# A change to a kernel

A Trainium2 kernel in Tile for eight cores. Each change is traced through the code before it is run; then its result is given, and at the end why.

## The inputs

From the reference program:

~~~python
D_MODEL = 1024
BATCH = 1
SEQ = 512
DEPTH = 2
N_MIXERS = 2
EPS = 1e-6
LRU_WIDTH = 1280
LRU_BLOCKS = 10
LRU_BLOCK_W = LRU_WIDTH // LRU_BLOCKS
LRU_CONV = 4
LRU_C = 8.0
N_HEADS = 16
HEAD_DIM = 64
N_KV = 4
GROUP = N_HEADS // N_KV
N_BRANCH = 3
CMP_BLOCK = 32
CMP_STRIDE = 16
CMP_HIDDEN = 256
SEL_BLOCK = 64
N_SELECT = 8
WINDOW = 512
Q_BLOCK = 64
FORCED_BONUS = 1e4
NEG = -1e30
Q_COLS = N_HEADS * HEAD_DIM
KV_COLS = 2 * N_KV * HEAD_DIM
NSA_IN = Q_COLS + N_BRANCH * KV_COLS + N_BRANCH * N_HEADS
D_FF = 3072
FFN_CONV = 3
kernel_name = "hybrid_rglru_nsa_convffn"
~~~

The reference program's inputs, by name, type and shape, before any split over the cores:

~~~text
x: bfloat16 [1, 512, 1024]
lru_norm_g: bfloat16 [1, 1024]
lru_w_in: bfloat16 [1, 1024, 2560]
lru_conv_w: bfloat16 [1, 4, 1280]
lru_conv_b: bfloat16 [1, 1280]
lru_gate_w: bfloat16 [1, 2, 10, 128, 128]
lru_gate_b: bfloat16 [1, 2, 1280]
lru_a_param: bfloat16 [1, 1280]
lru_w_out: bfloat16 [1, 1280, 1024]
nsa_norm_g: bfloat16 [1, 1024]
nsa_w_in: bfloat16 [1, 1024, 2608]
nsa_cmp_pos: bfloat16 [1, 2, 32, 64]
nsa_cmp_w1: bfloat16 [1, 2, 2048, 256]
nsa_cmp_b1: bfloat16 [1, 2, 256]
nsa_cmp_w2: bfloat16 [1, 2, 256, 64]
nsa_w_out: bfloat16 [1, 1024, 1024]
ffn_norm_g: bfloat16 [2, 1024]
ffn_w_in: bfloat16 [2, 1024, 6144]
ffn_conv_w: bfloat16 [2, 3, 3072]
ffn_conv_b: bfloat16 [2, 3072]
ffn_w_out: bfloat16 [2, 3072, 1024]
final_norm_g: bfloat16 [1024]
~~~

## The kernel

This version passes the check below. Parts that the changes do not touch are left out, as marked.

~~~python
from contextlib import ExitStack
import numpy as np
import ml_dtypes
import concourse.bass as bass
import concourse.tile as tile
from concourse import mybir
BF = mybir.dt.bfloat16
F32 = mybir.dt.float32
A = mybir.AluOpType
AF = mybir.ActivationFunctionType
X = mybir.AxisListType.X
GROUPS = [list(range(8))]
ALLC = ("core_a", "core_b", "hbm")
S = 512
N = 256
# ... lines 16 to 29 left out
def _consts():
    ident = np.eye(128, dtype=np.float32)
# ... lines 32 to 53 left out
    return ident.astype(bf16), cb, kaug, caug, np.ascontiguousarray(qaug.reshape(112, S))
def kernel(tc, ins, outs):
    E = mybir.EngineType
    with tc.manual_schedule(engines={E.PE, E.Activation, E.DVE, E.Pool}):
        _body(tc, ins, outs)
def _body(tc, ins, outs):
    nc = tc.nc
    out = outs[0]
# ... lines 62 to 67 stand in the diff
                        nc.inline_tensor(qaugn, name="qan"))
    es = ExitStack()
    W = es.enter_context(tc.sbuf_pool(name="W", bufs=1))
    R = es.enter_context(tc.sbuf_pool(name="R", bufs=1))
    wk = es.enter_context(tc.sbuf_pool(name="wk", bufs=2))
    ps = es.enter_context(tc.psum_pool(name="ps", bufs=1))
    def MM(shape=(128, N), dt=F32, tag="mm", name="mm"):
        return ps.tile(list(shape), dt, tag=tag, bufs=6 if tag == "mm" else 2, name=name)
    identt = W.tile([128, 128], BF, name="identt")
    cb = W.tile([128, 256], BF, name="cb")
    cf = W.tile([128, 257], F32, name="cf")
    ident = identt[:]
    tri, cmask = cb[:, 0:128], cb[:, 128:256].rearrange("p (q b) -> p q b", q=4)
    identf, onesf, valid = cf[:, 0:128], cf[:, 128:256], cf[:, 256:257]
    lwx = W.tile([128, 8, 256], BF, name="lwx")
    lwy = W.tile([128, 8, 256], BF, name="lwy")
    gw = W.tile([128, 2, 2, 128], BF, name="gw")
# ... lines 85 to 90 stand in the diff
    gcol = W.tile([128, 12], F32, name="gcol")
    fcw = W.tile([128, 2, 4, 3], BF, name="fcw")
    fcwf = W.tile([128, 2, 4, 3], F32, name="fcwf")
    apad = W.tile([128, 3, 2 + S], BF, name="apad")
    ru = [[R.tile([128, 8, N], BF, name=f"ru{c}{b}") for b in range(2)] for c in range(2)]
    rh = [[R.tile([128, 8, N], BF, name=f"rh{s}{c}") for c in range(2)] for s in range(3)]
    rs = [[R.tile([128, 8, 2], F32, name=f"rs{s}{c}") for c in range(2)] for s in range(3)]
    rm = [[R.tile([128, 8, N], BF, name=f"rm{c}{i}") for i in range(3)] for c in range(2)]
    ro = [R.tile([128, 8, N], BF, name=f"ro{c}") for c in range(2)]
# ... lines 100 to 110 stand in the diff
            sy.dma_start(out=dst[:, kk * 4:(kk + 1) * 4, :],
                         in_=lwi[0, kk * 512:(kk + 1) * 512, bass.ds(b0 + off, 256)].rearrange("(k p) c -> p k c", p=128))
    sy.dma_start(out=xt[0][:], in_=x[0, 0:128, :])
    sy.dma_start(out=identt[:], in_=id_d[:, :])
    for t in (1, 2, 3):
        sy.dma_start(out=xt[t][:], in_=x[0, t * 128:(t + 1) * 128, :])
    load_lw(lwx, 1280)
    grow = lp.tile([12, 128], BF, name="grow")
# ... lines 119 to 126 stand in the diff
    gp.dma_start(out=grow[10:11], in_=ins["nsa_norm_g"][0:1])
    for g in range(2):
        sy.dma_start(out=gw[:, g], in_=ins["lru_gate_w"][0, g, bass.ds((pid % 5) * 2, 2)].rearrange("b c d -> c b d"))
    load_lw(lwy, 0)
    xo = lp.tile([128, 4, 128], BF, name="xo")
    sy.dma_start(out=xo[:], in_=x[0, :, bass.ds(pid * 128, 128)].rearrange("(t p) c -> p t c", p=128))
    sy.dma_start(out=lwo[:], in_=ins["lru_w_out"][0].rearrange("(b p) d -> p b d", p=128))
    def ffn_loads(l):
        res = []
        for kk in range(4):
            for h in range(2):
                dst = fwi[l][h][:, kk * 2:(kk + 1) * 2, :]
                res.append((dst, ins["ffn_w_in"][l, kk * 256:(kk + 1) * 256, bass.ds(pid * 384 + 3072 * h, 384)].rearrange(
                    "(k p) c -> p k c", p=128), dst[0:1, 0, 0:1]))
        for hh in range(4):
            dst = fwo[l][:, hh * 2:hh * 2 + 2]
            res.append((dst.rearrange("p r i d -> p r (i d)"),
                        ins["ffn_w_out"][l, hh * 768:(hh + 1) * 768].rearrange("(r p i) d -> p r (i d)", p=128, i=3),
                        dst[0:1, 0, 0, 0:1]))
        return res
    for dst, src, _ in ffn_loads(0):
        sy.dma_start(out=dst, in_=src)
    for l in range(2):
# ... lines 150 to 155 stand in the diff
    def ag(dst, src, pat="R p f -> S p R f"):
        cc = state["cc"]
        sem = cc.sems[state["i"]]
        state["i"] += 1
# ... lines 160 to 166 stand in the diff
        pe.matmul(pw[:], warm[:, 0:128], warm[:], start=True, stop=True)
    ve.memset(onesf, 1.0)
    ve.memset(valid, 1.0)
    ve.memset(valid[0:31], 0.0)
    ve.memset(mhalf[:], -0.5)
    ve.memset(oner[:], 1.0)
    ve.memset(onesb[:], 1.0 / 1024)
    xpad = lp.tile([128, 2, 3 + S], BF, name="xpad")
    ve.memset(xpad[:, :, 0:3], 0.0)
    ve.memset(apad[:, :, 0:2], 0.0)
    hs = lp.tile([128, 2, S], F32, name="hs")
    us = [W.tile([128, 2, N], BF, name=f"us{c}") for c in range(2)]
    xT = [lx.tile([128, 8, N], BF, name=f"xT{c}") for c in range(2)]
    pcol = lp.tile([128, 2, 5], F32, name="pcol")
    sp = lp.tile([128, 2, 3], F32, name="sp")
    cdiag = lp.tile([128, 2, 4, 128], BF, name="cdiag")
    def gain_cols():
        pg = MM([128, 12], BF, tag="aux", name="pg")
        pe.transpose(pg[:, 0:8], grow[0:8, :], ident[0:8, 0:8])
        ve.tensor_copy(gcol[:, 0:8], pg[:, 0:8])
    def gain_cols2():
        pg = MM([128, 12], BF, tag="aux", name="pg")
        pe.transpose(pg[:, 0:11], grow[0:11, :], ident[0:11, 0:11])
        ve.tensor_copy(gcol[:, 8:11], pg[:, 8:11])
    def lru_cols():
        pp = MM([128, 2, 6], BF, tag="aux", name="pp")
        for b in range(2):
            pe.transpose(pp[:, b, 0:5], prow[0:5, b * 128:(b + 1) * 128], ident[0:5, 0:5])
        ve.tensor_copy(pcol[:], pp[:, :, 0:5])
        ap_ = pcol[:, :, 4]
# ... lines 197 to 208 stand in the diff
        pts = [MM([128, 4, N], BF, name="ptx") for _ in range(2)]
        for t in range(2):
            for d in range(8):
                pe.transpose(pts[d // 4][:, d % 4, t * 128:(t + 1) * 128], xt[2 * c + t][:, d * 128:(d + 1) * 128], ident)
        return pts
    def x_ev(c, pts):
        for d in range(4):
# ... lines 216 to 225 stand in the diff
    def diag_bc(rc):
        dgs = []
        for t in range(2):
            dg = wk.tile([128, 128], F32, name="dg", bufs=4)
            ve.tensor_scalar(dg[:], identf, rc[:, t:t + 1], None, A.mult)
            dgs.append(dg)
        return dgs
    def mm_bc(dgs):
        pb = MM(tag="aux", name="pb")
        for t in range(2):
            pe.matmul(pb[:, t * 128:(t + 1) * 128], onesf, dgs[t][:], start=True, stop=True)
        rb = wk.tile([128, N], F32, name="rb")
        sc.activation(rb[:], pb[:], AF.Copy)
        return rb
    def proj(w, c, b):
        p = MM(name="plx")
        for k in range(8):
            pe.matmul(p[:], w[:, k, b * 128:(b + 1) * 128], xT[c][:, k, :], start=(k == 0), stop=(k == 7))
# ... lines 244 to 253 stand in the diff
            ve.tensor_tensor(xpad[:, b, 3 + o:3 + o + N], pxs[b][:], rb[:], A.mult)
    def conv_b(c, b):
        o = c * N
        pc = MM(name="pc")
        for k in range(4):
# ... lines 259 to 265 stand in the diff
            pe.matmul(pgt[:, g, :], gw[:, g, b, :], xc[c][b][:], start=True, stop=False)
            pe.matmul(pgt[:, g, :], brow[0:1, g, b * 128:(b + 1) * 128], oner[:], start=False, stop=True)
        sc.activation(tg[c][:, b], pgt[:], AF.Tanh, scale=0.5)
        ve.tensor_scalar(LLt[c][:, b], tg[c][:, b, 0, :], 1.0, sp[:, b, 2:3], A.add, A.mult)
    def gates2(c):
        a2 = vv[c]
        th = lp.tile([128, 2, N], F32, name="th", bufs=1)
        sc.activation(a2[:], LLt[c][:], AF.Exp, scale=2.0)
        sc.activation(th[:], LLt[c][:], AF.Tanh, scale=-1.0)
        sc.activation(av[c][:], LLt[c][:], AF.Exp)
        for b in range(2):
# ... lines 277 to 364 stand in the diff
        o = c * N
        bt = mus[c]
        ve.tensor_tensor(bt[:], mus[c][:], bx[c][:], A.mult)
# ... lines 368 to 382 stand in the diff
    KT = [late.tile([71, S], BF, name=f"KT{h_}") for h_ in range(2)]
    KC = late.tile([71, 32], BF, name="KC")
    C2 = [late.tile([128, 16 + S], BF, name=f"C2{kv}") for kv in range(2)]
    b1c = late.tile([128, 4], F32, name="b1c")
    V = late.tile([128, 4, 2, 65], BF, name="V")
    gts = late.tile([128, 4, 6], F32, name="gts")
    hbc = late.tile([128, 4, 1], F32, name="hbc")
    HID = late.tile([128, 4, 32], BF, name="HID")
# ... lines 391 to 406 stand in the diff
            sy.dma_start(out=KT[h_][64:71, :], in_=ka_d[7 * h_:7 * h_ + 7, :])
        sy.dma_start(out=KC[64:71, :], in_=ca_d[:, :])
        for kv in range(2):
            sy.dma_start(out=posr[:, kv], in_=ins["nsa_cmp_pos"][0, kv].rearrange("(j i) d -> i j d", j=2))
        sy.dma_start(out=b1r[:], in_=ins["nsa_cmp_b1"][0].rearrange("k (t c) -> (k t) c", c=128))
        sy.dma_start(out=gfb[:], in_=ins["final_norm_g"].rearrange("(o c) -> o c", o=1).to_broadcast([128, 128]))
    def post_h(pout, hprev, hnew, c, st, gi):
        o = c * N
        ve.tensor_tensor(hnew[:, o:o + N], pout[:], hprev[:, o:o + N], A.add)
        hg = wk.tile([128, N], BF, name="hg")
        ve.tensor_scalar(hg[:], hnew[:, o:o + N], gcol[:, gi:gi + 1], None, A.mult)
        ag(rh[st][c][:], hg[:])
        sq = wk.tile([128, N], BF, name="sq")
        sc.activation(sq[:], hnew[:, o:o + N], AF.Square)
        return sq
    def send_ss(sq, c, st):
        pss = MM([128, 2], tag="aux", name="pss")
        for t in range(2):
            pe.matmul(pss[:, t:t + 1], sq[:, t * 128:(t + 1) * 128], onesb[:], start=True, stop=True)
        sss = wk.tile([128, 2], F32, name="sss")
        ve.tensor_scalar(sss[:], pss[:], EPS / 8, None, A.add)
        ag(rs[st][c][:], sss[:])
    def rstd_col(st, c):
        s1 = wk.tile([128, 2], F32, name="s1")
        ve.tensor_reduce(s1[:], rs[st][c][:].rearrange("p r t -> p t r"), X, A.add)
        rc = wk.tile([128, 2], F32, name="rc")
        gp.tensor_tensor(rc[:], s1[:], mhalf[:], A.pow)
        return rc
    def two_chunks(outp, hprev, hnew, st, gi, steps):
        pa = MM(name="po")
        outp[0](pa, 0, outp[1])
        sqa = post_h(pa, hprev, hnew, 0, st, gi)
        load(2)
        pb_ = MM(name="po")
        outp[2](pb_, 0, outp[1] // 2)
# ... lines 442 to 449 stand in the diff
        steps(sqb, rca, dga)
    def lru_out(c):
        def f(p, lo, hi):
            order = [(r, b) for b in range(2) for r in range(5)]
            for n in range(lo, hi):
                r, b = order[n]
# ... lines 456 to 463 left out
    def nsa_out(c):
        def f(p, lo, hi):
            for r in range(lo, hi):
                pe.matmul(p[:], nwo[:, r, :], ro[c][:, r, :], start=(r == 0), stop=(r == 7))
        return f
    def ffn_stage(l, st, hooks, loads=0):
# ... lines 470 to 475 left out
        for c in range(2):
            o = c * N
            src = rh[st][c]
            def mm(hf, i):
                p = MM(name="pf")
# ... lines 481 to 483 left out
            def conv_g(i, p):
# ... lines 485 to 491 left out
                gl = wk.tile([128, N], BF, name="gl", bufs=3)
                sc.activation(gl[:], cv[:], AF.Gelu_apprx_tanh)
                return gl
            def fin(i, p, gl):
                bb = wk.tile([128, N], BF, name="bb")
                ve.tensor_tensor(bb[:], p[:], rb[c][:], A.mult)
                m = wk.tile([128, N], BF, name="m", bufs=4)
                ve.tensor_tensor(m[:], gl[:], bb[:], A.mult)
                ag(rm[c][i][:], m[:])
                load(loads)
# ... lines 502 to 515 left out
            H(c, 4)
            b_2 = mm(1, 2)
            fin(2, b_2, g2)
            H(c, 5)
    def ffn_first(l, st):
        def steps(sqb, rca, dga):
# ... lines 522 to 530 stand in the diff
    fwo[1] = W.tile([128, 8, 3, 128], BF, name="fwo")
    def cmp_prep():
        pb1 = MM([128, 36], BF, tag="aux", name="pb1")
        pe.transpose(pb1[:, 32:36], b1r[:], ident[0:4, 0:4])
        for kv in range(2):
            pe.transpose(pb1[:, kv * 16:kv * 16 + 16], posr[:, kv].rearrange("i j d -> i (j d)"), ident[0:16, 0:16])
# ... lines 537 to 542 stand in the diff
    def p_q(c, rb):
        o = c * N
        pq = MM(name="pq")
        for k in range(8):
            pe.matmul(pq[:], wq[:, k, :], rh[1][c][:, k, :], start=(k == 0), stop=(k == 7))
        return pq
    def e_q(c, pq, rb):
        o = c * N
        for h_ in range(2):
            ve.scalar_tensor_tensor(QT[h_][0:64, o:o + N], pq[64 * h_:64 * h_ + 64, :], 0.125,
                                    rb[64 * h_:64 * h_ + 64, :], A.mult, A.mult)
    def p_k(c, w):
        pk = MM(name="pk")
        for k in range(8):
            pe.matmul(pk[:], w[:, k].rearrange("p b d -> p (b d)"), rh[1][c][:, k, :], start=(k == 0), stop=(k == 7))
        return pk
    def e_k(c, pk, rb):
        o = c * N
        for h_ in range(2):
            ve.tensor_tensor(KT[h_][0:64, o:o + N], pk[64 * h_:64 * h_ + 64, :], rb[64 * h_:64 * h_ + 64, :], A.mult)
    def e_kv0(c, p0, rb):
        o = c * N
        for kv in range(2):
            sl = slice(64 * kv, 64 * kv + 64)
            ve.tensor_tensor(C2[kv][0:64, 16 + o:16 + o + N], p0[sl, :], rb[sl, :], A.mult)
            lo = 16 if c == 0 else 0
            sc.activation(C2[kv][64:128, o + lo:o + N], C2[kv][0:64, o + lo + 16:o + N + 16], AF.Copy)
    def p_v(c, rc):
        for t in range(2):
            qt = 2 * c + t
            pv = MM([128, 134], name="pv")
            for k in range(8):
                pe.matmul(pv[:], rh[1][c][:, k, t * 128:(t + 1) * 128], wv12[:, k, :], start=(k == 0), stop=(k == 7))
            sc.activation(V[:, qt, :, 0:64], pv[:, 0:128].rearrange("p (b d) -> p b d", b=2), AF.Identity,
                          scale=rc[:, t:t + 1])
# ... lines 578 to 583 stand in the diff
    def cmp_mm(c):
        pc = MM([128, 4, 16], tag="aux", name="pcm")
        for kv in range(2):
            for t in range(2):
                for i in range(16):
                    pe.matmul(pc[:, kv * 2 + t, :], w1[kv][:, i, t * 128:(t + 1) * 128],
                              C2[kv][:, 256 * c + i:256 * c + i + 241:16], start=(i == 0), stop=(i == 15),
                              skip_group_check=True)
        return pc
    def cmp_act(c, pc):
        nn, nb0 = (15, 0) if c == 0 else (16, 15)
        if c == 0:
            ve.tensor_tensor(hbc[:, :, 0], pc[:, :, 0], b1c[:], A.add)
        z = wk.tile([128, 4, 16], F32, name="cz")
        z2 = wk.tile([128, 4, 16], F32, name="cz2")
        zz, y = z[:, :, 0:nn], z2[:, :, 0:nn]
        ve.tensor_tensor(zz, pc[:, :, 16 - nn:16], hbc[:].to_broadcast([128, 4, nn]), A.add)
        ve.tensor_tensor(y, zz, zz, A.mult)
        ve.tensor_scalar(y, y, 0.044715, 1.0, A.mult, A.add)
        ve.tensor_tensor(y, y, zz, A.mult)
        sc.activation(y, y, AF.Tanh, scale=0.7978845608028654)
        ve.scalar_tensor_tensor(HID[:, :, nb0:nb0 + nn], y, 1.0, zz, A.add, A.mult)
    def cmp_fin(c):
        nn, nb0 = (15, 0) if c == 0 else (16, 15)
        pkc = MM([64, 32], tag="aux", name="pkc")
        for t in range(2):
            pe.matmul(pkc[:, 0:nn], w2[:, 0, t, :], HID[:, t, nb0:nb0 + nn], start=(t == 0), stop=(t == 1))
        ve.tensor_scalar(KC[0:64, nb0:nb0 + nn], pkc[:, 0:nn], 0.5, None, A.mult)
        nv = nb0 + nn
        pvc = MM([32, 64], tag="aux", name="pvc")
# ... lines 614 to 626 left out
        for br in range(2):
# ... lines 628 to 635 left out
    def u_Sc(qt, hs_=(0, 1)):
        q0, nb = qt * 128, 8 * qt + 7
        scm = MM([128, 2, 32], tag="aux", name="scm")
        for h_ in hs_:
            pe.matmul(scm[:, h_, 0:nb], QT[h_][:, q0:q0 + 128], KC[:, 0:nb], start=True, stop=False, skip_group_check=True)
            pe.matmul(scm[:, h_, 0:nb], ident, cmask[:, qt, 0:nb], start=False, stop=True, skip_group_check=True)
        for h_ in hs_:
            ve.tensor_reduce(units[qt, h_][:, 2:3], scm[:, h_, 0:nb], X, A.max, negate=True)
    def u_M(qt, h_):
        mn = units[qt, h_]
        pm = MM([3, 128], BF, tag="aux", name="pm")
        pe.transpose(pm[:], mn[:], ident)
        sc.activation(QT[h_][64:67, qt * 128:(qt + 1) * 128], pm[:], AF.Copy)
    def u_T(qt, h_):
# ... lines 650 to 657 left out
            tiles = [MM([128, qt + 1, 128], name="st")[:] for _ in range(2)]
        for br in range(2):
# ... lines 660 to 673 left out
    def u_V(qt, h_):
        pT, pC = units[qt, h_]
        nb = 8 * qt + 7
        if h_ == 0:
            pos_[qt] = MM([128, 2, 3, 65], name="po4", tag="mm")
        po = pos_[qt]
        pe.matmul(po[:, h_, 0, :], pC[0:nb, :], VC[qt // 2][0:nb, :], start=True, stop=True, skip_group_check=True)
        for br in range(2):
            for j in range(qt + 1):
                pe.matmul(po[:, h_, 1 + br, :], pT[:, br, j, :], V[:, j, br, :], start=(j == 0), stop=(j == qt),
                          skip_group_check=True)
    def u_comb(qt):
        po = pos_[qt]
        scl = late.tile([128, 2, 3, 1], F32, name="scl", bufs=2)
        ve.reciprocal(scl[:, :, :, 0], po[:, :, :, 64])
        ve.tensor_tensor(scl[:, :, :, 0], scl[:, :, :, 0], gts[:, qt, :].rearrange("p (b h) -> p h b", b=3), A.mult)
        tm = late.tile([128, 2, 3, 64], F32, name="tm", bufs=2)
        ve.tensor_tensor(tm[:], po[:, :, :, 0:64], scl[:].to_broadcast([128, 2, 3, 64]), A.mult)
        oc = late.tile([128, 2, 64], BF, name="oc", bufs=2)
        with nc.allow_low_precision(reason="a sum of three terms, rounded once to bf16"):
            ve.tensor_reduce(oc[:], tm[:].rearrange("p h b d -> p h d b"), X, A.add)
        units["o", qt] = oc
    def u_o(qt):
        pot = MM([128, 128], BF, tag="aux", name="pot")
        pe.transpose(pot[:], units["o", qt][:].rearrange("p h d -> p (h d)"), ident)
        sc.activation(osend[qt // 2][:, (qt % 2) * 128:(qt % 2) * 128 + 128], pot[:], AF.Copy)
    h3 = wk.tile([128, S], F32, name="h")
    nsa = {}
    def nsa_steps(sqb, rca, dga):
        sc.preload_act_table_set("exp_and_others")
        pq = p_q(0, None)
        send_ss(sqb, 1, 1)
        pk = p_k(0, wk12)
        rba = mm_bc(dga)
# ... lines 708 to 789 stand in the diff
    cmp_prep()
    two_chunks((ffn_out(0, 0), 24, ffn_out(0, 1)), h1, h2, 1, 10, nsa_steps)
    h3n = late.tile([128, 4, 128], F32, name="h3n")
    def second_collective():
        cc1.close()
        sh = [t[:] for s in rm for t in s] + [t[:] for s in ru for t in s]
        state["cc"] = es.enter_context(tc.collective(replica_groups=GROUPS, shared_outs=sh, sems=10))
        state["i"] = 0
    def out_b():
        p = MM(name="po")
        nsa_out(1)(p, 0, 8)
        nsa["sq"] = post_h(p, h2, h3, 1, 2, 9)
    def ss_b():
        send_ss(nsa["sq"], 1, 2)
        second_collective()
    def rs_b():
# ... lines 806 to 812 stand in the diff
        pe.transpose(pn[:], h3[:, t * 128:(t + 1) * 128], identf)
# ... lines 814 to 825 stand in the diff
        sa = late.tile([128, 1], F32, name="sa", bufs=2)
        sc.activation(sq[:], hf[:], AF.Square, scale=1.0 / 32, accum_out=sa[:])
        msg = late.tile([128, 65], F32, name="msg", bufs=4)
        ve.tensor_tensor(msg[:].bitcast(BF)[:, 0:128], hf[:], gfb[:], A.mult)
        ve.tensor_scalar(msg[:, 64:65], sa[:], EPS / 8, None, A.add)
        ag(rfin(t)[:].bitcast(F32)[:, :, 0:65], msg[:])
    def fin_recv(t):
        s1 = late.tile([128, 1], F32, name="s1f", bufs=2)
        ve.tensor_reduce(s1[:], rfin(t)[:].bitcast(F32)[:, :, 64], X, A.add)
        rc = late.tile([128, 1], F32, name="rcf", bufs=2)
        gp.tensor_tensor(rc[:], s1[:], mhalf[:, 0:1], A.pow)
# ... lines 837 to 848 stand in the diff
~~~

## The check

Each version is built for the chip and then run in the instruction-level simulator with its race detector on. The run must end, and the outputs must be finite and agree with the reference within bounds. A version can fail by a data race, a semaphore race, a deadlock, NaN or inf, wrong values, a read of memory that it has not written, or a refusal by the build. The simulator fills memory that was never written with NaN and refuses most reads of bytes that still belong to an earlier tile. Tile gives a tile its slot at its first write; tiles of one tag take their slots in the order in which the code first writes them, while other ready work may be reordered; a deadlock over slots is found when the kernel is built. The race detector takes semaphore waits and drains, with what follows from them, as order. Queue order serves between TensorE's matmuls and transposes, except in the row-tile case below; on another engine it does not order a compute instruction's write after an earlier compute instruction's read, whatever the distance. It also counts as data races, when nothing orders them, two engines on one PSUM bank and 32-partition quadrant, reads included; two matmuls from different row tiles of one tiling mode into one bank and quadrant; and two Pool instructions in which different Q7 cores both read or both write the same 16 partitions, the cores being counted from each operand's start partition. A wait on an engine's compute instruction covers its earlier compute instructions. Most reads of SBUF or PSUM bytes last written under another tensor's name are refused, padding included.

## Change 1, to the kernel above

~~~diff
--- before.py
+++ after.py
@@ -62,6 +62,7 @@
     pe, ve, sc, gp, sy = nc.tensor, nc.vector, nc.scalar, nc.gpsimd, nc.sync
     pid = sy.partition_id()
     pidp = gp.partition_id()
+    pida = sc.partition_id()
     idn, cbn, kaugn, caugn, qaugn = _consts()
     id_d, cb_d = nc.inline_tensor(idn, name="idn"), nc.inline_tensor(cbn, name="cbn")
     ka_d, ca_d, qa_d = (nc.inline_tensor(kaugn, name="kan"), nc.inline_tensor(caugn, name="can"),
@@ -85,6 +86,14 @@
     lwo = W.tile([128, 10, 128], BF, name="lwo")
     fwi = [[W.tile([128, 8, 384], BF, name=f"fwi{h}") for h in range(2)], None]
     fwo = [W.tile([128, 8, 3, 128], BF, name="fwo"), None]
+    wq = W.tile([128, 8, 128], BF, name="wq")
+    wk12 = W.tile([128, 8, 2, 64], BF, name="wk12")
+    wkv0 = W.tile([128, 8, 2, 64], BF, name="wkv0")
+    wv12 = W.tile([128, 8, 134], BF, name="wv12")
+    wg48 = W.tile([128, 8, 48], BF, name="wg48")
+    nwo = W.tile([128, 8, 128], BF, name="nwo")
+    w1 = [W.tile([128, 16, 256], BF, name=f"w1{kv}") for kv in range(2)]
+    w2 = W.tile([128, 2, 2, 64], BF, name="w2")
     onesb = W.tile([128, 1], BF, name="onesb")
     oner = W.tile([1, N], BF, name="oner")
     mhalf = W.tile([128, 2], F32, name="mhalf")
@@ -100,11 +109,11 @@
     x = ins["x"]
     L = es.enter_context(ExitStack())
     lp = L.enter_context(tc.sbuf_pool(name="lp", bufs=1))
-    LX = es.enter_context(ExitStack())
-    lx = LX.enter_context(tc.sbuf_pool(name="lx", bufs=1, side="right"))
+    lx = lp
     xt = [lx.tile([128, 1024], BF, name=f"xt{t}") for t in range(4)]
     b0 = (pid % 5) * 256
     b0p = (pidp % 5) * 256
+    b0a = (pida % 5) * 256
     lwi = ins["lru_w_in"]
     def load_lw(dst, off):
         for kk in range(2):
@@ -119,8 +128,8 @@
     prow = lp.tile([5, 256], BF, name="prow")
     brow = lp.tile([1, 3, 256], BF, name="brow")
     sc.dma_start(out=grow[0:8], in_=ins["lru_norm_g"][0].rearrange("(k c) -> k c", k=8))
-    gp.dma_start(out=prow[0:4], in_=ins["lru_conv_w"][0, :, bass.ds(b0p, 256)])
-    gp.dma_start(out=prow[4:5], in_=ins["lru_a_param"][0:1, bass.ds(b0p, 256)])
+    sc.dma_start(out=prow[4:5], in_=ins["lru_a_param"][0:1, bass.ds(b0a, 256)])
+    sc.dma_start(out=prow[0:4], in_=ins["lru_conv_w"][0, :, bass.ds(b0a, 256)])
     gp.dma_start(out=brow[:, 0:2, :], in_=ins["lru_gate_b"][0:1, :, bass.ds(b0p, 256)])
     gp.dma_start(out=brow[:, 2, :], in_=ins["lru_conv_b"][0:1, bass.ds(b0p, 256)])
     gp.dma_start(out=grow[8:10], in_=ins["ffn_norm_g"][:, :])
@@ -150,6 +159,36 @@
         sy.dma_start(out=fcw[:, l, 0:3, :], in_=ins["ffn_conv_w"][l].rearrange("k (p i) -> p k i", i=3))
         sy.dma_start(out=fcw[:, l, 3, :], in_=ins["ffn_conv_b"][l].rearrange("(p i) -> p i", i=3))
     sy.dma_start(out=cb[:], in_=cb_d[:, :])
+    nwr = ins["nsa_w_in"][0].rearrange("(k p) c -> p k c", p=128)
+    g64 = (pid // 2) * 64
+    pend = []
+    def later(dst, src, mark):
+        pend.append((dst, src, mark))
+    def load(n=1):
+        for _ in range(n):
+            if pend:
+                dst, src, mark = pend.pop(0)
+                gp.memset(mark, 0.0)
+                sy.dma_start(out=dst, in_=src)
+    for kk in range(2):
+        later(wq[:, 4 * kk:4 * kk + 4], nwr[:, 4 * kk:4 * kk + 4, bass.ds(pid * 128, 128)], wq[0:1, 4 * kk, 0:1])
+    later(wg48[:], nwr[:, :, 2560:2608], wg48[0:1, 0, 0:1])
+    for br in (1, 2, 0):
+        for kv in range(2):
+            off = 1024 + 512 * br + 256 * kv
+            dst = wkv0[:, :, kv, :] if br == 0 else (wk12[:, :, br - 1, :] if kv == 0 else
+                                                    wv12[:, :, (br - 1) * 64:br * 64])
+            later(dst, nwr[:, :, bass.ds(g64 + off, 64)], dst[0:1, 0, 0:1])
+    for kv in range(2):
+        later(w2[:, kv], ins["nsa_cmp_w2"][0, kv].rearrange("(t p) d -> p t d", p=128), w2[0:1, kv, 0, 0:1])
+        for j in range(2):
+            for ih in range(2):
+                dst = w1[kv][64 * j:64 * j + 64, 8 * ih:8 * ih + 8]
+                later(dst, ins["nsa_cmp_w1"][0, kv, 1024 * j + 512 * ih:1024 * j + 512 * ih + 512].rearrange(
+                    "(i d) h -> d i h", d=64), dst[0:1, 0, 0:1])
+    for r in range(2):
+        dst = nwo[:, 4 * r:4 * r + 4]
+        later(dst, ins["nsa_w_out"][0, 512 * r:512 * r + 512].rearrange("(k p) d -> p k d", p=128), dst[0:1, 0, 0:1])
     shared = [t[:] for s in ru for t in s] + [t[:] for s in rh for t in s] + [t[:] for s in rs for t in s] + \
              [t[:] for s in rm for t in s] + [t[:] for t in ro]
     state = {"i": 0}
@@ -160,7 +199,7 @@
         inc = cc.remote_dma_broadcast_einops(dst, src, remote_sem=sem, repeat=pat)
         cc.wait_inc(sem, inc, acquire=[dst])
     sc.preload_act_table_set("natural_log_exp_and_others")
-    warm = lp.tile([128, 512], BF, name="warm")
+    warm = lp.tile([128, 512], BF, name="warm", tag="th")
     ve.memset(warm[:], 0.0)
     pw = MM([128, 512], name="pw")
     for _ in range(6):
@@ -197,12 +236,15 @@
         ve.scalar_tensor_tensor(sp[:, :, 0], ap_, -1.0, ap_, A.mult, A.max)
         sc.activation(sp[:, :, 1], sp[:, :, 0], AF.Exp, scale=-1.0)
         sc.activation(sp[:, :, 1], sp[:, :, 1], AF.Ln, bias=1.0)
+        for k in range(4):
+            gp.tensor_scalar(cdiag[:, 1, k, :], ident, pcol[:, 1, k:k + 1], None, A.mult)
+    def lru_cols2():
+        ap_ = pcol[:, :, 4]
         ve.tensor_scalar(sp[:, :, 0], ap_, -1.0, 0.0, A.mult, A.max)
         ve.tensor_tensor(sp[:, :, 2], sp[:, :, 0], sp[:, :, 1], A.add)
         ve.tensor_scalar(sp[:, :, 2], sp[:, :, 2], -4.0, None, A.mult)
-        for b in range(2):
-            for k in range(4):
-                (gp if b else ve).tensor_scalar(cdiag[:, b, k, :], ident, pcol[:, b, k:k + 1], None, A.mult)
+        for k in range(4):
+            ve.tensor_scalar(cdiag[:, 0, k, :], ident, pcol[:, 0, k:k + 1], None, A.mult)
     ssx = [lp.tile([128, 2], F32, name=f"ssx{c}") for c in range(2)]
     rcx = [lp.tile([128, 2], F32, name=f"rcx{c}") for c in range(2)]
     def x_tr(c):
@@ -216,10 +258,8 @@
             sc.activation(xT[c][:, d, :], pts[0][:, d, :], AF.Identity, scale=gcol[:, d:d + 1])
             ve.tensor_scalar(xT[c][:, 4 + d, :], pts[1][:, d, :], gcol[:, 4 + d:5 + d], None, A.mult)
     def x_ss(c):
-        sq = lp.tile([128, 1024], BF, name="sq0", tag="sqj", bufs=2)
-        sc.activation(sq[:], xt[2 * c][:], AF.Square, scale=1.0 / 32, accum_out=ssx[c][:, 0:1])
-        sq1 = lp.tile([128, 1024], BF, name="sq1", tag="sqj", bufs=2)
-        ve.scalar_tensor_tensor(sq1[:], xt[2 * c + 1][:], 1.0 / 1024, xt[2 * c + 1][:], A.mult, A.mult,
+        sc.activation(av[0][:].bitcast(BF).rearrange("p b n -> p (b n)"), xt[2 * c][:], AF.Square, scale=1.0 / 32, accum_out=ssx[c][:, 0:1])
+        ve.scalar_tensor_tensor(av[1][:].bitcast(BF).rearrange("p b n -> p (b n)"), xt[2 * c + 1][:], 1.0 / 1024, xt[2 * c + 1][:], A.mult, A.mult,
                                 accum_out=ssx[c][:, 1:2])
         ve.tensor_scalar(ssx[c][:], ssx[c][:], EPS, None, A.add)
         gp.tensor_tensor(rcx[c][:], ssx[c][:], mhalf[:], A.pow)
@@ -244,10 +284,10 @@
         return p
     xc = [[lp.tile([128, N], BF, name=f"xc{c}{b}") for b in range(2)] for c in range(2)]
     tg = [lp.tile([128, 2, 2, N], F32, name=f"tg{c}") for c in range(2)]
-    av = [lp.tile([128, 2, N], F32, name=f"av{c}") for c in range(2)]
+    av = [lp.tile([128, 2, N], F32, name=f"LL{c}") for c in range(2)]
     vv = [lp.tile([128, 2, N], F32, name=f"vv{c}") for c in range(2)]
     bx = [lp.tile([128, 2, N], BF, name=f"bx{c}") for c in range(2)]
-    yb = [lp.tile([128, 2, N], BF, name=f"yb{c}") for c in range(2)]
+    yb = [None, None]
     def x_evac(c, pxs, rb):
         o = c * N
         for b in range(2):
@@ -259,7 +299,7 @@
             pe.matmul(pc[:], cdiag[:, b, k, :], xpad[:, b, o + k:o + k + N], start=(k == 0), stop=False)
         pe.matmul(pc[:], brow[0:1, 2, b * 128:(b + 1) * 128], oner[:], start=False, stop=True)
         sc.activation(xc[c][b][:], pc[:], AF.Copy)
-    LLt = [lp.tile([128, 2, N], F32, name=f"LL{c}") for c in range(2)]
+    LLt = av
     def gate_b(c, b):
         pgt = MM([128, 2, N], name="pgt")
         for g in range(2):
@@ -277,88 +317,67 @@
             ve.scalar_tensor_tensor(bx[c][:, b], tg[c][:, b, 1, :], 1.0, xc[c][b][:], A.add, A.mult)
         ve.scalar_tensor_tensor(vv[c][:], a2[:], 1.0, th[:], A.add, A.mult)
     def y_evac(c, pys, rb):
+        yb[c] = lp.tile([128, 2, N], BF, name=f"yb{c}", tag=f"xt{c}")
         for b in range(2):
             ve.tensor_tensor(yb[c][:, b], pys[b][:], rb[:], A.mult)
     ve.tensor_copy(identf, ident)
-    x_ss(0)
     pts = x_tr(0)
     gain_cols()
+    lru_cols()
+    sc.preload_act_table_set("exp_and_others")
+    x_ss(0)
     ptsb = x_tr(1)
     x_ev(0, pts)
     dga = diag_bc(rcx[0])
-    lru_cols()
-    x_ev(1, ptsb)
     pxs = [proj(lwx, 0, 0)]
     rba = mm_bc(dga)
     pxs.append(proj(lwx, 0, 1))
+    x_ev(1, ptsb)
+    lru_cols2()
     x_evac(0, pxs, rba)
     x_ss(1)
-    sc.preload_act_table_set("exp_and_others")
     conv_b(0, 0)
     pxs = [proj(lwx, 1, 0)]
     conv_b(0, 1)
     gate_b(0, 0)
-    dgb = diag_bc(rcx[1])
     pxs.append(proj(lwx, 1, 1))
     gate_b(0, 1)
+    dgb = diag_bc(rcx[1])
     rbb = mm_bc(dgb)
     x_evac(1, pxs, rbb)
-    pys = [proj(lwy, 0, 0)]
+    pys = [proj(lwy, 0, b) for b in range(2)]
     conv_b(1, 0)
+    y_evac(0, pys, rba)
     conv_b(1, 1)
     gates2(0)
-    pys.append(proj(lwy, 0, 1))
+    yg = lp.tile([128, 2, N], BF, name="yg")
+    gp.tensor_tensor(yg[:], yb[0][:], yb[0][:], A.mult)
+    gp.tensor_scalar(yg[:], yg[:], 0.044715, 1.0, A.mult, A.add)
+    gp.tensor_tensor(yg[:], yg[:], yb[0][:], A.mult)
     gate_b(1, 0)
     gate_b(1, 1)
     pys2 = [proj(lwy, 1, b) for b in range(2)]
-    y_evac(0, pys, rba)
     h = wk.tile([128, S], F32, name="h")
     ph = MM([128, 4, 128], BF, tag="aux", name="ph")
     for t in range(4):
         pe.transpose(ph[:, t, :], xo[:, t, :], ident)
     gates2(1)
+    gyA = lp.tile([128, 2, N], BF, name="gyA", tag="xt2")
+    sc.activation(yg[:], yg[:], AF.Tanh, scale=0.7978845608028654)
     sc.preload_act_table_set("sqrt_and_others")
+    ve.scalar_tensor_tensor(gyA[:], yg[:], 1.0, yb[0][:], A.add, A.mult)
     y_evac(1, pys2, rbb)
     gain_cols2()
-    LX.close()
-    nw = es.enter_context(tc.sbuf_pool(name="nw", bufs=1, side="right"))
-    wq = nw.tile([128, 8, 128], BF, name="wq")
-    wk12 = nw.tile([128, 8, 2, 64], BF, name="wk12")
-    wkv0 = nw.tile([128, 8, 2, 64], BF, name="wkv0")
-    wv12 = nw.tile([128, 8, 134], BF, name="wv12")
-    nwo = nw.tile([128, 8, 128], BF, name="nwo")
-    nwr = ins["nsa_w_in"][0].rearrange("(k p) c -> p k c", p=128)
-    g64 = (pid // 2) * 64
-    pend = []
-    def later(dst, src, mark):
-        pend.append((dst, src, mark))
-    def load(n=1):
-        for _ in range(n):
-            if pend:
-                dst, src, mark = pend.pop(0)
-                ve.memset(mark, 0.0)
-                sy.dma_start(out=dst, in_=src)
-    later(wq[:], nwr[:, :, bass.ds(pid * 128, 128)], wq[0:1, 0, 0:1])
-    for br in (1, 2, 0):
-        for kv in range(2):
-            off = 1024 + 512 * br + 256 * kv
-            dst = wkv0[:, :, kv, :] if br == 0 else (wk12[:, :, br - 1, :] if kv == 0 else
-                                                    wv12[:, :, (br - 1) * 64:br * 64])
-            later(dst, nwr[:, :, bass.ds(g64 + off, 64)], dst[0:1, 0, 0:1])
-    for br in range(3):
-        dst = wv12[:, :, 128 + 2 * br:130 + 2 * br]
-        later(dst, nwr[:, :, bass.ds(pid * 2 + 2560 + 16 * br, 2)], dst[0:1, 0, 0:1])
     mus = []
     for c in range(2):
         mu = vv[c]
-        sc.activation(mu[:], vv[c][:], AF.Sqrt, scale=0.25)
+        sc.activation(mu[:], vv[c][:], AF.Sqrt, scale=0.0625)
         mus.append(mu)
     sc.preload_act_table_set("gelu_apprx_tanh_and_others")
-    gys = []
-    for c in range(2):
-        gy = lp.tile([128, 2, N], BF, name="gy", bufs=2)
-        sc.activation(gy[:], yb[c][:], AF.Gelu_apprx_tanh)
-        gys.append(gy)
+    gyB = lp.tile([128, 2, N], BF, name="gyB", tag="xt3")
+    sc.activation(gyB[:], yb[1][:], AF.Gelu_apprx_tanh)
+    gys = [gyA, gyB]
+    load(2)
     cc1 = es.enter_context(ExitStack())
     state["cc"] = cc1.enter_context(tc.collective(replica_groups=GROUPS, shared_outs=shared, sems=len(shared)))
     for c in range(2):
@@ -368,15 +387,16 @@
         for b in range(2):
             ve.tensor_tensor_scan(hs[:, b, o:o + N], av[c][:, b], bt[:, b],
                                   0.0 if c == 0 else hs[:, b, o - 1:o], A.mult, A.add)
-            ve.tensor_tensor(us[c][:, b, :], hs[:, b, o:o + N], gys[c][:, b], A.mult)
+            if c == 0:
+                ve.tensor_tensor(us[c][:, b, :], hs[:, b, o:o + N], gys[c][:, b], A.mult)
+            else:
+                ve.scalar_tensor_tensor(us[c][:, b, :], hs[:, b, o:o + N], 2.0, gys[c][:, b], A.mult, A.mult)
             ag(ru[c][b][:], us[c][:, b, :])
-    load(2)
+    load(1)
     ve.tensor_copy(fcwf[:], fcw[:])
     ve.tensor_copy(h[:].rearrange("p (t c) -> p t c", t=4), ph[:])
     L.close()
     late = es.enter_context(tc.sbuf_pool(name="late", bufs=1))
-    w1 = [late.tile([128, 16, 256], BF, name=f"w1{kv}") for kv in range(2)]
-    w2 = late.tile([128, 2, 2, 64], BF, name="w2")
     posr = late.tile([16, 2, 2, 64], BF, name="posr")
     b1r = late.tile([4, 128], BF, name="b1r")
     QT = [late.tile([71, S], BF, name=f"QT{h_}") for h_ in range(2)]
@@ -391,16 +411,6 @@
     VC = [late.tile([32, 65], BF, name=f"VC{c}") for c in range(2)]
     osend = [late.tile([128, N], BF, name=f"osend{c}") for c in range(2)]
     gfb = late.tile([128, 128], BF, name="gfb")
-    for kv in range(2):
-        for j in range(2):
-            for ih in range(2):
-                dst = w1[kv][64 * j:64 * j + 64, 8 * ih:8 * ih + 8]
-                later(dst, ins["nsa_cmp_w1"][0, kv, 1024 * j + 512 * ih:1024 * j + 512 * ih + 512].rearrange(
-                    "(i d) h -> d i h", d=64), dst[0:1, 0, 0:1])
-        later(w2[:, kv], ins["nsa_cmp_w2"][0, kv].rearrange("(t p) d -> p t d", p=128), w2[0:1, kv, 0, 0:1])
-    for r in range(2):
-        dst = nwo[:, 4 * r:4 * r + 4]
-        later(dst, ins["nsa_w_out"][0, 512 * r:512 * r + 512].rearrange("(k p) d -> p k d", p=128), dst[0:1, 0, 0:1])
     def late_smalls():
         for h_ in range(2):
             sy.dma_start(out=QT[h_][64:71, :], in_=qa_d[bass.ds(pid * 14 + 7 * h_, 7), :])
@@ -442,8 +452,6 @@
         send_ss(sqa, 0, st)
         outp[2](pb_, outp[1] // 2, outp[1])
         sqb = post_h(pb_, hprev, hnew, 1, st, gi)
-        if st == 0:
-            late_smalls()
         load(2)
         rca = rstd_col(st, 0)
         dga = diag_bc(rca)
@@ -522,9 +530,10 @@
             box = {}
             def rsb():
                 box["dg"] = diag_bc(rstd_col(st, 1))
-            ffn_stage(l, st, {(0, 0): [lambda: send_ss(sqb, 1, st)], (0, 1): [lambda: mm_bc(dga)], (0, 3): [rsb],
+            ffn_stage(l, st, {(0, 0): [lambda: send_ss(sqb, 1, st)], (0, 1): [lambda: mm_bc(dga), rsb],
                               (1, 0): [lambda: mm_bc(box["dg"])]}, loads=2)
         return steps
+    late_smalls()
     h1 = wk.tile([128, S], F32, name="h")
     two_chunks((lru_out(0), 10, lru_out(1)), h, h1, 0, 8, ffn_first(0, 0))
     fwi[1] = [W.tile([128, 8, 384], BF, name=f"fwi{h_}") for h_ in range(2)]
@@ -537,6 +546,8 @@
         ve.tensor_copy(b1c[:], pb1[:, 32:36])
         for kv in range(2):
             ve.tensor_copy(C2[kv][:, 0:16], pb1[:, kv * 16:kv * 16 + 16])
+        for br in range(3):
+            gp.tensor_copy(wv12[:, :, 128 + 2 * br:130 + 2 * br], wg48[:, :, bass.ds(pidp * 2 + 16 * br, 2)])
         gp.memset(V[:, :, :, 64:65], 1.0)
         for c in range(2):
             gp.memset(VC[c][:, 64:65], 1.0)
@@ -578,6 +589,8 @@
             sc.activation(gts[:, qt, :], pv[:, 128:134], AF.Identity, scale=rc[:, t:t + 1])
         g = gts[:, 2 * c:2 * c + 2, :]
         sc.activation(g, g, AF.Tanh, scale=0.5)
+    def gate_fin(c):
+        g = gts[:, 2 * c:2 * c + 2, :]
         ve.tensor_scalar(g, g, 0.5, 0.5, A.mult, A.add)
         if c == 0:
             ve.tensor_scalar(gts[:, 0, 0:2], gts[:, 0, 0:2], valid, None, A.mult)
@@ -708,82 +721,84 @@
         e_q(0, pq, rba)
         p0 = p_k(0, wkv0)
         e_k(0, pk, rba)
+        p_v(0, rca)
         e_kv0(0, p0, rba)
-        p_v(0, rca)
-        pend.extend(ffn_loads(1))
         u_S(0, 0)
         u_S(0, 1)
+        nsa["rcb"] = rstd_col(1, 1)
+        dgb = diag_bc(nsa["rcb"])
+        pend.extend(ffn_loads(1))
+        pq = p_q(1, None)
         pc = cmp_mm(0)
-        rcb = rstd_col(1, 1)
+        rbb = mm_bc(dgb)
         cmp_act(0, pc)
-        dgb = diag_bc(rcb)
+        e_q(1, pq, rbb)
+        pk = p_k(1, wk12)
         u_S(1, 0)
         u_S(1, 1)
-        rbb = mm_bc(dgb)
-        pq = p_q(1, None)
         cmp_fin(0)
+        e_k(1, pk, rbb)
         u_Sc(0)
+        p0 = p_k(1, wkv0)
         u_Sc(1)
-        pk = p_k(1, wk12)
         load(2)
         u_M(0, 0)
         u_M(0, 1)
+        e_kv0(1, p0, rbb)
+        u_T(0, 0)
         u_M(1, 0)
+        u_T(0, 1)
         u_M(1, 1)
-        e_q(1, pq, rbb)
-        u_T(0, 0)
-        u_T(0, 1)
         load(2)
-        p0 = p_k(1, wkv0)
-        e_k(1, pk, rbb)
+        p_v(1, nsa["rcb"])
         u_T(1, 0)
-        u_T(1, 1)
-        e_kv0(1, p0, rbb)
-        load(2)
         u_V(0, 0)
         u_V(0, 1)
+        gate_fin(0)
         u_comb(0)
-        p_v(1, rcb)
+        u_T(1, 1)
+        pc = cmp_mm(1)
         u_V(1, 0)
         u_V(1, 1)
         u_comb(1)
+        u_o(0)
         u_S(2, 0)
-        pc = cmp_mm(1)
-        u_o(0)
+        cmp_act(1, pc)
         u_o(1)
         ag(ro[0][:], osend[0][:])
-        cmp_act(1, pc)
+        load(2)
         u_S(2, 1)
+        gate_fin(1)
         cmp_fin(1)
         u_Sc(2)
-        load(2)
         u_M(2, 0)
         u_M(2, 1)
         u_S(3, 0)
+        u_Sc(3, (0,))
         u_T(2, 0)
-        u_Sc(3, (0,))
+        u_M(3, 0)
         load(2)
-        u_M(3, 0)
         u_T(2, 1)
         u_V(2, 0)
         u_S(3, 1)
         u_Sc(3, (1,))
-        load(2)
         u_T(3, 0)
         u_V(2, 1)
         u_comb(2)
         u_M(3, 1)
+        pa = MM(name="po")
+        nsa_out(0)(pa, 0, 8)
         u_T(3, 1)
+        sqa = post_h(pa, h2, h3, 0, 2, 9)
         u_o(2)
         u_V(3, 0)
-        pa = MM(name="po")
-        nsa_out(0)(pa, 0, 8)
+        send_ss(sqa, 0, 2)
+        load(2)
         u_V(3, 1)
         u_comb(3)
-        sqa = post_h(pa, h2, h3, 0, 2, 9)
         u_o(3)
         ag(ro[1][:], osend[1][:])
-        send_ss(sqa, 0, 2)
+        load(2)
         rca3 = rstd_col(2, 0)
         nsa["dg"] = diag_bc(rca3)
     h2 = wk.tile([128, S], F32, name="h")
@@ -806,7 +821,7 @@
         nsa["dgb"] = diag_bc(rstd_col(2, 1))
     load(99)
     sc.preload_act_table_set("gelu_apprx_tanh_and_others")
-    ffn_stage(1, 2, {(0, 0): [lambda: mm_bc(nsa["dg"])], (0, 1): [out_b], (0, 2): [ss_b], (0, 4): [rs_b],
+    ffn_stage(1, 2, {(0, 0): [lambda: mm_bc(nsa["dg"])], (0, 1): [out_b], (0, 2): [ss_b], (0, 3): [rs_b],
                      (1, 0): [lambda: mm_bc(nsa["dgb"])]})
     for t in range(4):
         pn = MM([128, 128], tag="aux", name="pn")
@@ -814,12 +829,14 @@
         sc.activation(h3n[:, t, :], pn[:], AF.Copy)
     def rfin(t):
         return ru[t // 2][t % 2]
-    def fin_send(t):
+    def fin_mm(t):
         c, o = t // 2, (t % 2) * 128
         po = MM([128, 128], name="pof")
         for n in range(24):
             i, r = n // 8, n % 8
             pe.matmul(po[:], rm[c][i][:, r, o:o + 128], fwo[1][:, r, i, :], start=(n == 0), stop=(n == 23))
+        return po
+    def fin_send(t, po):
         hf = late.tile([128, 128], F32, name="hf", bufs=2)
         ve.tensor_tensor(hf[:], po[:], h3n[:, t, :], A.add)
         sq = late.tile([128, 128], F32, name="sqf", bufs=2)
@@ -837,12 +854,11 @@
         ob = late.tile([128, 8, 128], BF, name="ob", bufs=2)
         ve.tensor_scalar(ob[:], rfin(t)[:, :, 0:128], rc[:], None, A.mult)
         sy.dma_start(out=out[0, t * 128:(t + 1) * 128, :], in_=ob[:].rearrange("p r c -> p (r c)"))
-    fin_send(0)
-    fin_send(1)
-    fin_send(2)
+    for t in range(3):
+        fin_send(t, fin_mm(t))
+    po = fin_mm(3)
     fin_recv(0)
-    fin_send(3)
-    fin_recv(1)
-    fin_recv(2)
-    fin_recv(3)
+    fin_send(3, po)
+    for t in range(1, 4):
+        fin_recv(t)
     es.close()
~~~

### Trace

1. Hunks in order.
   - `pida` gives a partition id on ScalarE.
   - The NSA weights move into pool W, and `wg48` is new there.
   - `lx = lp`.
   - The `prow` loads move to the ScalarE queue.
   - `pend`/`later`/`load` move up, and the mark changes from `ve.memset` to `gp.memset`.
   - `warm` takes tag `th`.
   - `lru_cols` is split, and `cdiag[:,0]` moves to `lru_cols2`.
   - `x_ss` writes its junk into `av` viewed as BF.
   - `av` is named LL and `LLt = av`.
   - `yb`, `gyA`, `gyB` take tags xt0 to xt3, and the chunk 0 gelu is built from tanh.
   - Sqrt scale becomes 0.0625, and `us` for c=1 gains a factor 2.0.
   - `late_smalls` moves earlier.
   - The gate columns of `wv12` are copied on Pool from `wg48`.
   - `gate_fin` is split off, the NSA steps are reordered, and `fin_mm` is split from `fin_send`.

2. Does the chunk 0 arithmetic keep its value? `yg` becomes (0.044715·y²+1)·y, then its tanh; `gyA` = (tanh+1)·y, which is twice gelu. Sqrt of 0.0625·v is half of sqrt of 0.25·v, so `hs` is halved in both chunks and the carry `hs[:, b, o-1:o]` is consistent. For c=0, half times twice is right. For c=1, `2.0` times `gyB` restores it. Values agree.

3. Do the shared tags bite? `yb0` is first written in `y_evac(0)`, after `x_ss(0)` and `x_tr(0)`, the only readers of `xt[0]`. `yb1` follows the readers of `xt[1]` in the same way. `gyA` on xt2 and `gyB` on xt3 come after `x_ss(1)` and `x_tr(1)`. Each tile is written in full before it is read. `warm` is last read by the six warm matmuls, long before `th`.

4. Is `LLt = av` safe? `gates2` reads `LLt` into `a2`, then into `th`, and last runs `sc.activation(av[c][:], LLt[c][:], AF.Exp)` in place, element for element. `x_ss(1)` puts junk there before `gate_b(0, 0)` writes LL. The BF view is 2×512 = 1024 elements, equal to an `xt` row.

5. PSUM slots, tag mm, 6 buffers: pw 1, pts 2 and 3, ptsb 4 and 5, first proj 6. The seventh (proj b=1) takes pw's slot. The eighth (pc) needs pts[0], released by `x_ev(0)`, already emitted. The ninth needs pts[1], the same. The tenth and eleventh need ptsb, released by `x_ev(1)`, emitted before `x_evac(0)`. The twelfth needs `pxs[0]` of chunk 0, which `x_evac(0)` frees. No cycle there. `u_S` stands in omitted lines, so the NSA order cannot be traced fully.

6. Space, bytes per partition while lp is open. W: identt 256, cb 512, cf 1028, lwx and lwy 8192, gw 1024, lwo 2560, fwi 12288, fwo 6144, apad 3084, us 2048, new tiles 28000, small ones about 800: 65936. `fwi[1]` and `fwo[1]` repeat the earlier names and so share slots. R: 16384+24576+384+24576+8192 = 74112. Printed wk: about 16000. lp: about 51700 (xt 8192, xT 8192, tg 8192, hs, av and vv 4096 each, the rest smaller). The sum is about 207750. The Trainium skill's SBUF page gives about 208 KiB usable, 212992. Some wk tiles lie in omitted lines, so the total stays open at roughly 5 KB of slack; nothing printed exceeds it.

7. Is `wg48` loaded before its copy? `pend` starts wq, wq, wg48. `load(2)` after `gyB` and `load(1)` after the scans issue all three, and `cmp_prep` comes after them. Columns `pidp * 2 + 16 * br` of a tile starting at 2560 equal the old `pid * 2 + 2560 + 16 * br`. Both operands are in SBUF, legal for Pool. `p_v(0)` reads 128:134 after the copy. Nothing is read unwritten.

8. Gates: `gate_fin(0)` precedes `u_comb(0)`, and `gate_fin(1)` precedes `u_comb(2)`. The table order also holds: Ln runs under the natural-log set, then exp is preloaded, and the last Tanh of the LRU part runs before the sqrt preload.

9. What does `gp.memset(mark, 0.0)` touch? Most marks start at partition 0. For `w1` with j=1, `dst = w1[kv][64 * j:64 * j + 64, ...]` and the mark is `dst[0:1, 0, 0:1]`, so partition 64. Cores are counted from the operand's start partition, so core 0 writes partitions 64–79 here. A 128-partition Pool write has core 4 there. Formerly this was a VectorE memset, with no such question.

10. Are those marks ordered against full-width Pool writes? Numbering `pend`: 1–2 wq, 3 wg48, 4–9 the k/v parts, 10 w2[0], 11–12 `w1[0]` j=0, 13–14 j=1, 15 w2[1], 16–17 `w1[1]` j=0, 18–19 j=1, 20–21 nwo. Early loads take 1–3, `two_chunks` takes 4–7, and `load(loads)` with loads=2 in each `fin` takes two more. With three `fin` calls per chunk (two of them in omitted lines), the last `fin(2, b_2, g2)` issues 18 and 19, both at partition 64. Next in the Pool stream comes `cmp_prep`: `gp.tensor_copy(wv12[:, :, 128 + 2 * br:130 + 2 * br], ...)` over 128 partitions.

11. What does that copy wait for? It reads `wg48`, whose DMA was entry 3, and it writes columns of `wv12` apart from `w1`. At most it waits for `wv12` DMAs, entries below 10. None of these follows mark 19. The sync queue waits for the mark, but Pool does not wait for that DMA. The Trainium skill's GPSIMD page says consecutive Pool instructions are not a barrier between Q7 cores, so core 4 may begin the copy while core 0 still works on the mark. Different cores then both write partitions 64–79 with no semaphore between, which the check counts as a data race.

12. Could the omitted `fin` calls move this pair away? With two calls per chunk, entries 18–19 fall to the `load(2)` calls of the second `two_chunks`. Full-width Pool `pow` in `rstd_col` follows there, and whether the printed waits cover that pair is not settled. The pair in step 11 rests on three fins per chunk, which the uses of `rm[c][i]` for i = 0..2 support.

13. Remaining places: `late_smalls` only moves sync DMAs to after `late` is open. In the tail, `fin_mm(3)` reads the same `rm` and `fwo` as before. Both close.

14. Weighing: values, tags and traced slots hold; space is tight but unproved either way. The partition-64 marks on Pool beside a 128-partition Pool copy are unordered in program text, whatever the timing. The forecast is a data race reported between Pool instructions.

Verdict before the run: it fails with a data race (chance of passing: 27 in 100).

### Result

The version passed the check.

## Why change 1 passed

A near version was refused by the build:

~~~text
ValueError: Not enough space for pool "lp" with 59.5 kb per partition, max_allocated=0 in MemoryType.SB. There was 54.34375 kb per partition left
Pool allocated at kernel.py:128
~~~

From that version to this one:

~~~diff
--- before.py
+++ after.py
@@ -200,5 +200,5 @@
         cc.wait_inc(sem, inc, acquire=[dst])
     sc.preload_act_table_set("natural_log_exp_and_others")
-    warm = lp.tile([128, 512], BF, name="warm")
+    warm = lp.tile([128, 512], BF, name="warm", tag="th")
     ve.memset(warm[:], 0.0)
     pw = MM([128, 512], name="pw")
@@ -285,8 +285,8 @@
     xc = [[lp.tile([128, N], BF, name=f"xc{c}{b}") for b in range(2)] for c in range(2)]
     tg = [lp.tile([128, 2, 2, N], F32, name=f"tg{c}") for c in range(2)]
-    av = [lp.tile([128, 2, N], F32, name=f"av{c}") for c in range(2)]
+    av = [lp.tile([128, 2, N], F32, name=f"LL{c}") for c in range(2)]
     vv = [lp.tile([128, 2, N], F32, name=f"vv{c}") for c in range(2)]
     bx = [lp.tile([128, 2, N], BF, name=f"bx{c}") for c in range(2)]
-    yb = [lp.tile([128, 2, N], BF, name=f"yb{c}") for c in range(2)]
+    yb = [None, None]
     def x_evac(c, pxs, rb):
         o = c * N
@@ -300,5 +300,5 @@
         pe.matmul(pc[:], brow[0:1, 2, b * 128:(b + 1) * 128], oner[:], start=False, stop=True)
         sc.activation(xc[c][b][:], pc[:], AF.Copy)
-    LLt = [lp.tile([128, 2, N], F32, name=f"LL{c}") for c in range(2)]
+    LLt = av
     def gate_b(c, b):
         pgt = MM([128, 2, N], name="pgt")
@@ -318,4 +318,5 @@
         ve.scalar_tensor_tensor(vv[c][:], a2[:], 1.0, th[:], A.add, A.mult)
     def y_evac(c, pys, rb):
+        yb[c] = lp.tile([128, 2, N], BF, name=f"yb{c}", tag=f"xt{c}")
         for b in range(2):
             ve.tensor_tensor(yb[c][:, b], pys[b][:], rb[:], A.mult)
@@ -362,5 +363,5 @@
         pe.transpose(ph[:, t, :], xo[:, t, :], ident)
     gates2(1)
-    gyA = lp.tile([128, 2, N], BF, name="gy", bufs=2)
+    gyA = lp.tile([128, 2, N], BF, name="gyA", tag="xt2")
     sc.activation(yg[:], yg[:], AF.Tanh, scale=0.7978845608028654)
     sc.preload_act_table_set("sqrt_and_others")
@@ -374,5 +375,5 @@
         mus.append(mu)
     sc.preload_act_table_set("gelu_apprx_tanh_and_others")
-    gyB = lp.tile([128, 2, N], BF, name="gy", bufs=2)
+    gyB = lp.tile([128, 2, N], BF, name="gyB", tag="xt3")
     sc.activation(gyB[:], yb[1][:], AF.Gelu_apprx_tanh)
     gys = [gyA, gyB]
~~~

The place most likely to break was space in pool `lp`. The change puts the NSA weights in `W` for the whole kernel, while `lx = lp` adds `xt` and `xT` to `lp`. The build refused the near version: `lp` needed 59.5 KB and 54.34375 KB was left.

The six hunks cut only `lp`. `warm` under `tag="th"` saves 1 KB. `av` under the LL names with `LLt = av` saves 4 KB. `yb` on xt0 and xt1 saves 2 KB, and `gyA` and `gyB` on xt2 and xt3 save 2 KB. That is 9 KB, so `lp` needs 50.5 KB and 3.84 KB stays free. The deciding rule comes from the message: a pool must fit what is left per partition.

Sharing must also leave no live reader. `x_ss` and `x_tr` finish with `xt` before `y_evac` and the gelu tiles write there, and the warm matmuls precede `th`. `gates2` reads `LLt` into `a2` and `th` before `sc.activation(av[c][:], LLt[c][:], AF.Exp)` overwrites it in place. The junk that `x_ss(1)` writes in `av` precedes `gate_b(0, 0)`. The 0.0625 scale halves `hs`; the doubled `gyA` and the factor `2.0` cancel that.

On a chip. No chip run of this version is shown, and a pass in the simulator leaves that open.

The trace in hindsight. Step 11 went wrong. It set `gp.memset(mark, 0.0)` on partition 64 beside the 128-partition `gp.tensor_copy(wv12[...])` and concluded that no semaphore lay between them. It listed only the waits that the data of the copy would need, and took that list as all the waits on Pool. The waits of this kernel are generated, not written, so their absence in the text proves nothing. The core counting of steps 9 and 10 holds, and so does the load count if each chunk has three `fin` calls, two of which stand in omitted lines. One detail of step 9 is false: the mark `dst[0:1, 0, 0:1]` writes partition 64 alone, not 64–79, though it still lies in the 16 partitions of core 4 of a full-width write. The run reported no race on this pair; what separated or excused it is not visible in the printed lines.

Step 14's ranking rests on the same assumption; step 12 left its fallback pair unsettled and claimed no race there.

Step 6 had the right place and an `lp` of about 51700 bytes, which matches 50.5 KB (51712 bytes), but the slack was 3.84 KB rather than about 5. Steps 3, 4 and 5 hold on recount: steps 3 and 4 close the risks of the shared SBUF tags, and step 5 finds no cycle in the PSUM slots that it traces but leaves the NSA order open.

To carry over. When a change keeps more weights resident and pays for it by putting tiles on shared tags, add up the pool in bytes and check each shared slot's last reader against its next first write. An unwritten wait in a kernel whose waits are generated is no proof of a race.
